# A change to a kernel

A Trainium2 kernel in Tile for eight cores. Each change is traced through the code before it is run; then its result is given, and at the end why.

## The inputs

From the reference program:

~~~python
D_MODEL = 1024
BATCH = 1
SEQ = 256
DEPTH = 2
N_A_LAYERS = DEPTH // 2
N_B_LAYERS = DEPTH - N_A_LAYERS
HGRN_HEADS = 8
HGRN_DK = D_MODEL // HGRN_HEADS
HGRN_DV = D_MODEL // HGRN_HEADS
HGRN_CHUNK = 64
DIFF_HEADS = 8
DIFF_DH = D_MODEL // (2 * DIFF_HEADS)
DIFF_DV = 2 * DIFF_DH
Q_BLOCK = 128
N_EXPERTS = 16
N_GROUPS = 4
EXPERTS_PER_GROUP = N_EXPERTS // N_GROUPS
TOP_K = 2
D_EXPERT = 512
MOE_BLOCK = 128
DEEPNORM_ALPHA = (2.0 * DEPTH) ** 0.25
DEEPNORM_BETA = (8.0 * DEPTH) ** -0.25
LN_EPS = 1e-5
RMS_EPS = 1e-6
kernel_name = "yoco_hgrn2_diffattn_grouped_moe"
_drawn_inputs = setup_float32
def setup_float32(seed: int = 0) -> dict:
    key = jax.random.key(0)
    ks = jax.random.split(key, 20)
    D = D_MODEL
    nrm = jax.random.normal
    f32 = jnp.float32
    d_a = HGRN_HEADS * HGRN_DK
    d_bq = 2 * DIFF_HEADS * DIFF_DH
    d_bv = DIFF_HEADS * DIFF_DV
    return {
        "x": nrm(ks[0], (BATCH, SEQ, D), f32),
        "a_w_in": nrm(ks[1], (N_A_LAYERS, D, 4 * d_a), f32) * D ** -0.5,
        "a_lb": nrm(ks[2], (N_A_LAYERS + 1, d_a), f32) * 0.1,
        "a_norm_g": 1.0 + 0.02 * nrm(ks[3], (N_A_LAYERS, HGRN_HEADS, HGRN_DV), f32),
        "a_w_out": nrm(ks[4], (N_A_LAYERS, d_a, D), f32) * d_a ** -0.5 * DEEPNORM_BETA,
        "kv_w": nrm(ks[5], (D, d_bq + d_bv), f32) * D ** -0.5,
        "b_w_q": nrm(ks[6], (N_B_LAYERS, D, d_bq), f32) * D ** -0.5,
        "b_lam": nrm(ks[7], (N_B_LAYERS, 4, DIFF_DH), f32) * 0.1,
        "b_subln_g": 1.0 + 0.02 * nrm(ks[8], (N_B_LAYERS, DIFF_DV), f32),
        "b_w_out": nrm(ks[9], (N_B_LAYERS, d_bv, D), f32) * d_bv ** -0.5 * DEEPNORM_BETA,
        "ln1_g": 1.0 + 0.02 * nrm(ks[10], (DEPTH, D), f32),
        "ln1_b": 0.02 * nrm(ks[11], (DEPTH, D), f32),
        "ln2_g": 1.0 + 0.02 * nrm(ks[12], (DEPTH, D), f32),
        "ln2_b": 0.02 * nrm(ks[13], (DEPTH, D), f32),
        "router_w": nrm(ks[14], (D, N_EXPERTS), f32) * D ** -0.5,
        "router_b": 0.01 * nrm(ks[15], (N_EXPERTS,), f32),
        "moe_w_gate": nrm(ks[16], (DEPTH, N_EXPERTS, D, D_EXPERT), f32) * D ** -0.5,
        "moe_w_up": nrm(ks[17], (DEPTH, N_EXPERTS, D, D_EXPERT), f32) * D ** -0.5,
        "moe_w_down": nrm(ks[18], (DEPTH, N_EXPERTS, D_EXPERT, D), f32) * D_EXPERT ** -0.5 * DEEPNORM_BETA,
    }
def setup_float32(seed=0):
    import zlib
    import numpy as np
    out = dict(_drawn_inputs(seed))
    spreads = {}
    factors = {'a_norm_g': 4.729, 'b_subln_g': 5.101}
    for name, (base, spread) in spreads.items():
        noise = np.random.default_rng([zlib.crc32(name.encode()), seed]).standard_normal(out[name].shape)
        drawn = base * np.exp(spread * noise) if base else spread * noise
        out[name] = __import__('jax').numpy.asarray(drawn.astype(out[name].dtype))
    for name, factor in factors.items():
        out[name] = (out[name] * factor).astype(out[name].dtype)
    return out
def setup_inputs():
    return {k: jnp.asarray(v).astype(jnp.bfloat16) for k, v in setup_float32(0).items()}
~~~

## The kernel

This version passes the check below. Parts that the changes do not touch are left out, as marked.

~~~python
import math
from concourse import mybir
import concourse.bass as bass
BF = mybir.dt.bfloat16
HF = mybir.dt.float16
F32 = mybir.dt.float32
AF = mybir.ActivationFunctionType
OP = mybir.AluOpType
AX = mybir.AxisListType
G = [list(range(8))]
ALL = ("core_a", "core_b", "hbm")
SYNC = mybir.DependencyInfo(mybir.DependencyClass.Sync, mybir.DependencyReason.DATA)
ET = mybir.EngineType
ALPHA = 4.0 ** 0.25
LAM_INIT = 0.8 - 0.6 * math.exp(-0.3)
P = 128
def input_shard_spec():
    return {
        "a_lb": (None, ALL),
        "a_norm_g": (None, ALL, None),
        "b_w_q": (None, None, ALL),
        "moe_w_gate": (None, ALL, None, None),
        "moe_w_up": (None, ALL, None, None),
        "moe_w_down": (None, ALL, None, None),
    }
def kernel(tc, ins, outs):
    nc = tc.nc
    from contextlib import ExitStack
    with ExitStack() as ctx:
# ... lines 30 to 36 stand in the diff
            cnt[0] += 1
            return pp.tile(shape, dt, tag="ps", name=f"ps{cnt[0]}")
        def sb(shape, dt=F32, name=None, bufs=1):
            cnt[0] += 1
# ... lines 41 to 75 stand in the diff
        wg = [wp.tile([P, 2, 8, 512], BF, name=f"wg{l}") for l in range(2)]
        wu = [wp.tile([P, 2, 8, 512], BF, name=f"wu{l}") for l in range(2)]
        wd = [wp.tile([P, 2, 4, 1024], BF, name=f"wd{l}") for l in range(2)]
        pending = []
        def queue_moe(l):
            for e in range(2):
                for w, n in ((wg, "moe_w_gate"), (wu, "moe_w_up")):
                    src = ins[n][l, e].rearrange("(kt p) f -> p kt f", p=P)
                    for h in range(2):
                        pending.append((w[l][:, e, h * 4:(h + 1) * 4], src[:, h * 4:(h + 1) * 4]))
            for e in range(2):
                src = ins["moe_w_down"][l, e].rearrange("(kt p) f -> p kt f", p=P)
# ... lines 88 to 93 left out
        queue_wo(wo_a, "a_w_out")
        queue_moe(0)
        pending.append((wqk[:, 0], ins["b_w_q"][0].rearrange("(kt p) c -> p kt c", p=P)))
        ksrc = ins["kv_w"].rearrange("(kt p) c -> p kt c", p=P)
        for j in range(2):
            pending.append((wqk[:, 1 + j], ksrc[:, :, bass.ds(pid_s * P + j * 1024, P)]))
        queue_wo(wo_b, "b_w_out")
        queue_moe(1)
        def load_next(n, after=None):
            for k in range(n):
                if not pending:
                    return
                dst, src = pending.pop(0)
# ... lines 107 to 113 stand in the diff
        V.memset(onesf[:], 1.0)
        GP.affine_select(out=idf[:], in_=onesf[:], pattern=[[-1, P]], compare_op=OP.is_equal, fill=0.0, base=0, channel_multiplier=1)
        V.tensor_copy(ident[:], idf[:])
        idh = cp.tile([P, P], HF, name="idh")
        V.tensor_copy(idh[:], idf[:])
        on128 = cp.tile([P, P], BF, name="on128")
        V.memset(on128[:], 1.0 / 128)
        on1024 = cp.tile([P, P], BF, name="on1024")
        V.memset(on1024[:], 1.0 / 1024)
        upf = cp.tile([P, P], F32, name="upf", tag="tmpf")
        GP.affine_select(out=upf[:], in_=onesf[:], pattern=[[1, P]], compare_op=OP.is_gt, fill=0.0, base=0, channel_multiplier=-1)
        cntm = cp.tile([P, P], HF, name="cntm")
        V.scalar_tensor_tensor(cntm[:], idf[:], 1000.0, upf[:], OP.mult, OP.add)
        oneh = cp.tile([P, P], HF, name="oneh")
# ... lines 128 to 130 left out
        iot = cp.tile([P, 256], HF, name="iot")
        V.tensor_copy(iot[:], iof[:])
        eps5 = cp.tile([P, 1], F32, name="eps5")
        V.memset(eps5[:], 1e-5)
        eps6 = cp.tile([P, 1], F32, name="eps6")
        V.memset(eps6[:], 1e-6)
        qz = cp.tile([P, 2, 256], HF, name="qz")
        V.memset(qz[:], 0.0)
        bd = cp.tile([P, P], F32, name="bd")
        GP.affine_select(out=bd[:], in_=onesf[:], pattern=[[1, P]], compare_op=OP.is_ge, fill=0.0, base=0, channel_multiplier=-1)
        V.memset(bd[0:64, 64:128], 0.0)
        cmf = cp.tile([P, P], F32, name="cmf", tag="tmpf")
        zf = cp.tile([P, P], F32, name="zf", tag="tmpz")
        V.memset(zf[:], 0.0)
        GP.affine_select(out=cmf[:], in_=zf[:], pattern=[[-1, P]], compare_op=OP.is_ge, fill=-1e30, base=0, channel_multiplier=1)
        cmask = cp.tile([P, P], BF, name="cmask")
        V.tensor_copy(cmask[:], cmf[:])
# ... lines 148 to 153 stand in the diff
        lb = cp.tile([P, 1], F32, name="lb")
# ... lines 155 to 161 stand in the diff
            V.tensor_copy(prm[:], prm_ps[:])
            lbm = cp.tile([P, 1], F32, name="lbm")
            V.tensor_tensor(lbm[:], prm[:, 64:65], prm[:, 65:66], OP.max)
            lbd = cp.tile([P, 2], F32, name="lbd")
            V.tensor_scalar(lbd[:], prm[:, 64:66], lbm[:], None, OP.subtract)
            lbe = cp.tile([P, 2], F32, name="lbe")
            S.activation(lbe[:], lbd[:], AF.Exp)
            lbs = cp.tile([P, 1], F32, name="lbs")
            V.tensor_tensor(lbs[:], lbe[:, 0:1], lbe[:, 1:2], OP.add)
            lbr = cp.tile([P, 1], F32, name="lbr")
            V.reciprocal(lbr[:], lbs[:])
            V.tensor_tensor(lb[:], lbe[:, 0:1], lbr[:], OP.mult)
# ... lines 174 to 179 stand in the diff
            V.tensor_tensor(lmp[:], li[:, :, 0, :], li[:, :, 1, :], OP.mult)
            lms = cp.tile([P, 2], F32, name="lms")
            V.tensor_reduce(lms[:], lmp[:], AX.X, OP.add)
            lme = cp.tile([P, 2], F32, name="lme")
# ... lines 184 to 190 stand in the diff
        for t in range(2):
            tp = ps([P, 8, P], BF)
            for kt in range(8):
                T.transpose(tp[:, kt], x_sb[:, t, kt * P:(kt + 1) * P], ident[:])
            V.tensor_copy(xT[:, 0:4, t * P:(t + 1) * P], tp[:, 0:4])
            S.copy(xT[:, 4:8, t * P:(t + 1) * P], tp[:, 4:8])
        def projT(w):
            o = ps([P, 256])
            for kt in range(8):
# ... lines 200 to 205 stand in the diff
        ef = sb([P, 256], F32, "ef")
        S.activation(ef[:], nf[:], AF.Exp)
        qps = projT(w_in[:, 0])
        L2 = sb([P, 256], F32, "L2")
        S.activation(L2[:], ef[:], AF.Ln, bias=1.0)
        L1 = sb([P, 256], F32, "L1")
        S.activation(L1[:], ef[:], AF.Ln, bias=1.0, scale=lb[:])
        lf = sb([P, 256], F32, "lf")
        V.tensor_tensor(lf[:], L1[:], L2[:], OP.subtract)
        u = sb([P, 256], F32, "u")
        GP.tensor_tensor(u[:], nf[:], L2[:], OP.subtract)
# ... lines 217 to 235 left out
        vps = ps([P, 2, P])
# ... lines 237 to 260 left out
        st = [None, kv[0], None, None]
# ... lines 262 to 265 left out
        S.copy(stb[1][:], kv[0][:])
        st[2] = sb([P, P], F32, "st2")
        s1 = sb([P, P], F32, "s1")
        V.tensor_copy(s1[:], kv[0][:])
        V.scalar_tensor_tensor(st[2][:], s1[:], e3[:, 1, 63:64], kv[1][:], OP.mult, OP.add)
        V.tensor_tensor(AT[:, 0], aps[0][:], bd[:], OP.mult)
        S.copy(stb[2][:], st[2][:])
        V.scalar_tensor_tensor(stb[3][:], st[2][:], e3[:, 2, 63:64], kv[2][:], OP.mult, OP.add)
        V.tensor_tensor(AT[:, 1], aps[1][:], bd[:], OP.mult)
        ng = sb([P, 256], F32, "ng")
        V.tensor_scalar(ng[:], gps[:], -1.0, 43.0, OP.mult, OP.min)
        eg = sb([P, 256], F32, "eg")
# ... lines 278 to 286 stand in the diff
            for n in (2 * t, 2 * t + 1):
                if n:
                    T.matmul(ops[:, n * 64:(n + 1) * 64], stb[n][:], q3T[:, n * 64:(n + 1) * 64], start=False, stop=True, skip_group_check=True)
        def head_norm(o, finish, mid=None):
            sq = sb([P, 256], BF, "sq")
            S.activation(sq[:], o[:], AF.Square)
            if mid:
                mid()
            ms = ps([P, 256])
            T.matmul(ms[:], on128[:], sq[:], start=True, stop=True)
            rs = sb([P, 256], F32, "rs")
            S.activation(rs[:], ms[:], AF.Ln, bias=eps6[:])
            S.activation(rs[:], rs[:], AF.Exp, scale=-0.5)
            finish(o, rs)
        onT = sp.tile([P, 256], HF, name="onT")
        og = sb([P, 256], F32, "og")
        def hgrn_gate():
            sg = sb([P, 256], F32, "sg")
            S.activation(sg[:], lg[:], AF.Exp, scale=-1.0)
            V.scalar_tensor_tensor(og[:], sg[:], prm[:, 66:67], ops[:], OP.mult, OP.mult)
        mark = [None]
# ... lines 308 to 432 stand in the diff
                    gp = ps([P, per, 2, C])
# ... lines 434 to 447 stand in the diff
                    uu = ps([P, 4, C])
                    for w, o in ((wg, g), (wu, uu)):
                        for ft in range(4):
                            for kt in range(8):
                                T.matmul(o[:, ft], w[l][:, e, kt, ft * P:(ft + 1) * P], xg[:, kt, e], start=(kt == 0), stop=(kt == 7))
                    sg = sb([P, 4, C], F32, "silu" + n, 2)
                    S.activation(sg[:], g[:], AF.Silu)
                    V.tensor_tensor(hT[:, e], uu[:], sg[:], OP.mult)
                    if e == 0:
                        nb = 1 if C == 64 else 2
                        cols = 2 * C // nb
                        ct = sb([cols, nb, P, 2], HF, "ct" + n)
                        ctp = ps([cols, nb, 2, P], HF)
                        for k in range(nb):
                            for t in range(2):
# ... lines 463 to 468 stand in the diff
                    for hh in range(2):
                        yp = ps([cols, 512])
                        for e in ((0, 1) if nb == 1 else (k,)):
                            o = yp[e * C:(e + 1) * C] if nb == 1 else yp[:]
                            for ft in range(4):
                                T.matmul(o, hT[:, e, ft], wd[l][:, e, ft, hh * 512:(hh + 1) * 512], start=(ft == 0), stop=(ft == 3))
                        if hh:
                            S.copy(Y[:, k, 512:], yp[:])
                        else:
                            V.tensor_copy(Y[:, k, :512], yp[:])
                ws = []
                for d0 in range(0, 8, 2):
                    cps = ps([P, 2, 256])
                    for j in range(2):
                        for k in range(nb):
                            T.matmul(cps[:, j], Y[:, k, (d0 + j) * P:(d0 + j + 1) * P], ct[:, k].rearrange("p q t -> p (q t)"), start=(k == 0), stop=(k == nb - 1))
                    if not first:
                        V.tensor_tensor(ysb[:, d0:d0 + 2], ysb[:, d0:d0 + 2], cps[:], OP.add)
                    elif (d0 // 2) % 2:
                        S.copy(ysb[:, d0:d0 + 2], cps[:])
                    else:
# ... lines 490 to 531 stand in the diff
            nk = P * (bq + 1)
            sc[bq] = ps([P, 2, nk])
# ... lines 534 to 541 stand in the diff
            nmx = sb([P, 2], F32, f"nmx{bq}")
            V.tensor_reduce(nmx[:], sc[bq][:], AX.X, OP.max, negate=True)
            pe[bq] = sb([P, 2, nk], F32, f"pe{bq}")
# ... lines 545 to 554 stand in the diff
            V.reciprocal(pr[:], pl[bq][:])
            pr1 = sb([P, 1], F32, f"pr1{bq}")
            V.tensor_tensor(pr1[:], pr[:, 1:2], nlam[:], OP.mult)
            a0 = sb([P, nk], F32, f"a0{bq}")
# ... lines 559 to 569 stand in the diff
            for kb in range(bq + 1):
                T.transpose(atp[bq][:, kb], a[bq][:, kb * P:(kb + 1) * P], idh[:])
        V.tensor_copy(aT[:, 1:3], atp[1][:])
        S.copy(aT[:, 0:1], atp[0][:])
        T.matmul(op2[:, P:256], v2[:, 0], aT[:, 1], start=True, stop=False, skip_group_check=True)
# ... lines 575 to 588 stand in the diff
~~~

## The check

Each version is built for the chip and then run in the instruction-level simulator with its race detector on. The run must end, and the outputs must be finite and agree with the reference within bounds. A version can fail by a data race, a semaphore race, a deadlock, NaN or inf, wrong values, a read of memory that it has not written, or a refusal by the build. The simulator fills memory that was never written with NaN and refuses most reads of bytes that still belong to an earlier tile. Tile gives a tile its slot at its first write; tiles of one tag take their slots in the order in which the code first writes them, while other ready work may be reordered; a deadlock over slots is found when the kernel is built.

## Change 1, to the kernel above

~~~diff
--- before.py
+++ after.py
@@ -30,7 +30,8 @@
         cp = ctx.enter_context(tc.sbuf_pool(name="const", bufs=1))
         wp = ctx.enter_context(tc.sbuf_pool(name="wts", bufs=1))
         sp = ctx.enter_context(tc.sbuf_pool(name="work", bufs=1))
-        pp = ctx.enter_context(tc.psum_pool(name="ps", bufs=8))
+        pp = ctx.enter_context(tc.psum_pool(name="ps", bufs=7))
+        wpp = ctx.enter_context(tc.psum_pool(name="psw", bufs=1))
         cnt = [0]
         cur = [sp]
         def ps(shape, dt=F32):
@@ -41,35 +42,40 @@
             return cur[0].tile(shape, dt, tag=name, name=name + f"_{cnt[0]}", bufs=bufs)
         ctx.enter_context(tc.manual_schedule(engines={ET.PE, ET.Activation, ET.DVE, ET.SP}))
         V, S, T, GP = nc.vector, nc.scalar, nc.tensor, nc.gpsimd
+        junk = cp.tile([P, 512], BF, name="junk")
+        V.memset(junk[:], 0.0)
+        wps = wpp.tile([P, 512], F32, name="wps")
+        def warm(n):
+            for _ in range(n):
+                T.matmul(wps[:], junk[:, 0:P], junk[:], start=True, stop=True)
         def exchange(out, in_, **kw):
             with tc.collective(replica_groups=G, shared_outs=[out], sems=1) as cc:
                 (r,) = cc.sems
                 inc = cc.remote_dma_broadcast_einops(out, in_, remote_sem=r, **kw)
                 cc.wait_inc(r, inc, acquire=[out])
         SET = "natural_log_exp_and_others"
-        S.preload_act_table_set(SET)
+        rows = cp.tile([P, P], BF, name="rows")
+        V.memset(rows[64:96, :], 0.0)
+        V.memset(rows[96:128, :], 0.0)
+        S.dma_start(out=rows[64:66, :], in_=ins["a_lb"][:, :])
+        S.dma_start(out=rows[66:67, :], in_=ins["a_norm_g"][0])
+        S.dma_start(out=rows[67:68, :], in_=ins["b_subln_g"][:, :])
+        for i, n in enumerate(("ln1_g", "ln1_b", "ln2_g", "ln2_b")):
+            S.dma_start(out=rows[i * 16:(i + 1) * 16, :], in_=ins[n].rearrange("l (dt p) -> (l dt) p", p=P))
+        rw = cp.tile([P, 8, 16], BF, name="rw")
+        S.dma_start(out=rw[:], in_=ins["router_w"].rearrange("(kt p) e -> p kt e", p=P))
+        rb = cp.tile([32, 16], BF, name="rb")
+        lam_in = cp.tile([P, 256], BF, name="lam_in")
+        gbr = cp.tile([32, 2, 1024], BF, name="gbr")
         pid_s = nc.sync.partition_id()
         pid_v = nc.vector.partition_id()
-        x_sb = wp.tile([P, 2, 1024], BF, name="x_sb")
-        w_in = wp.tile([P, 4, 8, P], BF, name="w_in")
+        x_sb = wp.tile([P, 2, 1024], BF, name="x_sb", tag="xs")
+        w_in = wp.tile([P, 4, 8, P], BF, name="w_in", tag="wi")
         for t in range(2):
             nc.sync.dma_start(out=x_sb[:, t], in_=ins["x"][0, t * P:(t + 1) * P, :])
         wsrc = ins["a_w_in"][0].rearrange("(kt p) c -> p kt c", p=P)
         for j in (1, 0, 2, 3):
             nc.sync.dma_start(out=w_in[:, j], in_=wsrc[:, :, bass.ds(pid_s * P + j * 1024, P)])
-        rows = cp.tile([P, P], BF, name="rows")
-        V.memset(rows[:], 0.0)
-        nc.gpsimd.dma_start(out=rows[64:66, :], in_=ins["a_lb"][:, :])
-        nc.gpsimd.dma_start(out=rows[66:67, :], in_=ins["a_norm_g"][0])
-        nc.gpsimd.dma_start(out=rows[67:68, :], in_=ins["b_subln_g"][:, :])
-        for i, n in enumerate(("ln1_g", "ln1_b", "ln2_g", "ln2_b")):
-            nc.gpsimd.dma_start(out=rows[i * 16:(i + 1) * 16, :], in_=ins[n].rearrange("l (dt p) -> (l dt) p", p=P))
-        rw = cp.tile([P, 8, 16], BF, name="rw")
-        rb = cp.tile([32, 16], BF, name="rb")
-        lam_in = cp.tile([P, 256], BF, name="lam_in")
-        nc.gpsimd.dma_start(out=rb[:], in_=ins["router_b"][:].partition_broadcast(32))
-        nc.gpsimd.dma_start(out=lam_in[:], in_=ins["b_lam"][0].flatten().partition_broadcast(P))
-        nc.gpsimd.dma_start(out=rw[:], in_=ins["router_w"].rearrange("(kt p) e -> p kt e", p=P))
         wo_a = wp.tile([P, 8, 1024], BF, name="wo_a", tag="wo")
         wo_b = wp.tile([P, 8, 1024], BF, name="wo_b", tag="wo")
         wqk = wp.tile([P, 3, 8, P], BF, name="wqk")
@@ -107,7 +113,8 @@
                 d = nc.sync.dma_start(out=dst, in_=src)
                 if after is not None and k == 0:
                     tc.add_manual_dep(d.ins, after.ins.name, SYNC, reason="weight loads stay behind the exchange")
-        load_next(5)
+        load_next(7)
+        S.preload_act_table_set(SET)
         idf = cp.tile([P, P], F32, name="idf")
         ident = cp.tile([P, P], BF, name="ident")
         onesf = cp.tile([P, P], F32, name="onesf")
@@ -148,6 +155,10 @@
         smask = cp.tile([P, 4, 64], F32, name="smask")
         V.memset(smask[:], 1.0)
         V.memset(smask[:, :, 0:1], 0.0)
+        GP.dma_start(out=rb[:], in_=ins["router_b"][:].partition_broadcast(32))
+        GP.dma_start(out=lam_in[:], in_=ins["b_lam"][0].flatten().partition_broadcast(P))
+        for i, n in enumerate(("ln2_g", "ln2_b")):
+            GP.dma_start(out=gbr[:, i], in_=ins[n][1].partition_broadcast(32))
         prm = cp.tile([P, P], F32, name="prm")
         def lnp(i, l):
             return prm[:, i * 16 + l * 8: i * 16 + l * 8 + 8]
@@ -155,7 +166,7 @@
         ln1mlb = cp.tile([P, 1], F32, name="ln1mlb")
         nlam = cp.tile([P, 1], F32, name="nlam")
         bg = cp.tile([P, 1], F32, name="bg")
-        rbf = cp.tile([32, 16], F32, name="rbf")
+        rbf = cp.tile([32, 4, 2, 4], F32, name="rbf")
         def gate_params():
             prm_ps = ps([P, P], BF)
             T.transpose(prm_ps[:], rows[:], ident[:])
@@ -174,6 +185,25 @@
             lbl = cp.tile([P, 1], F32, name="lbl")
             S.activation(lbl[:], lbs[:], AF.Ln)
             V.tensor_tensor(ln1mlb[:], lbd[:, 1:2], lbl[:], OP.subtract)
+        prma = cp.tile([P, P], F32, name="prma")
+        grw = cp.tile([P, 2, 8, 18], HF, name="grw")
+        brw = cp.tile([P, 2, 8, 16], HF, name="brw")
+        gwb = cp.tile([32, 2, 2, 16], F32, name="gwb")
+        dg = cp.tile([P, 8, P], BF, name="dg")
+        def router_params():
+            V.tensor_scalar(prma[:], prm[:], ALPHA, None, OP.mult)
+            for l in range(2):
+                V.memset(grw[:, l, :, 16:17], -1.0 / 1024)
+                V.memset(grw[:, l, :, 17:18], 1.0 / 1024)
+                V.tensor_tensor(grw[:, l, :, 0:16], rw[:], lnp(0, l).unsqueeze(2).broadcast_to([P, 8, 16]), OP.mult)
+                V.tensor_tensor(brw[:, l], rw[:], lnp(1, l).unsqueeze(2).broadcast_to([P, 8, 16]), OP.mult)
+            gp = ps([32, 2, 2, 16])
+            for l in range(2):
+                for kt in range(8):
+                    T.matmul(gp[:, l, 0], oneh[:, :32], grw[:, l, kt, 0:16], start=(kt == 0), stop=(kt == 7))
+                for kt in range(8):
+                    T.matmul(gp[:, l, 1], oneh[:, :32], brw[:, l, kt], start=(kt == 0), stop=(kt == 7))
+            V.tensor_copy(gwb[:], gp[:])
         def late_params():
             lmp = cp.tile([P, 2, 64], F32, name="lmp", tag="tmpz")
             li = lam_in[:].rearrange("p (a b d) -> p a b d", a=2, b=2)
@@ -184,7 +214,7 @@
             S.activation(lme[:], lms[:], AF.Exp)
             V.scalar_tensor_tensor(nlam[:], lme[:, 1:2], -LAM_INIT, lme[:, 0:1], OP.add, OP.subtract)
             V.tensor_scalar(bg[:], prm[:, 67:68], 1.0 - LAM_INIT, None, OP.mult)
-            V.tensor_copy(rbf[:], rb[:])
+            V.tensor_scalar(rbf[:], rb[:].rearrange("p (g j) -> p g j", g=4).unsqueeze(2).broadcast_to([32, 4, 2, 4]), 0.5, None, OP.mult)
         phase = tc.sbuf_pool(name="hgrn", bufs=1, reuse_waits="tile")
         cur[0] = phase.__enter__()
         xT = sb([P, 8, 256], BF, "xT")
@@ -200,6 +230,7 @@
                 T.matmul(o[:], w[:, kt], xT[:, kt, :], start=(kt == 0), stop=(kt == 7))
             return o
         gate_params()
+        router_params()
         fps = projT(w_in[:, 1])
         nf = sb([P, 256], F32, "nf")
         V.tensor_scalar(nf[:], fps[:], -1.0, 43.0, OP.mult, OP.min)
@@ -278,9 +309,6 @@
         S.activation(eg[:], ng[:], AF.Exp)
         lg = sb([P, 256], F32, "lg")
         S.activation(lg[:], eg[:], AF.Ln, bias=1.0)
-        xown = sp.tile([P, 8, 32], F32, name="xown")
-        V.tensor_copy(xown[:], xT[:, :, bass.ds(pid_v * 32, 32)])
-        late_params()
         ops = ps([P, 256])
         for t in range(2):
             T.matmul(ops[:, t * P:(t + 1) * P], v[:, t], AT[:, t], start=True, stop=False, skip_group_check=True)
@@ -308,125 +336,168 @@
         def fin_a(o, rs):
             mark[0] = V.tensor_tensor(onT[:], og[:], rs[:], OP.mult)
         head_norm(ops, fin_a, hgrn_gate)
-        load_next(3, after=mark[0])
+        load_next(5, after=mark[0])
+        xs = sb([P, 8, 32], F32, "xs")
+        V.tensor_scalar(xs[:], xT[:, :, bass.ds(pid_v * 32, 32)], ALPHA, None, OP.mult)
+        xhi = sp.tile([P, 8, 32], HF, name="xhi")
+        V.tensor_copy(xhi[:], xs[:])
+        xlo = sp.tile([P, 8, 32], HF, name="xlo")
+        V.tensor_tensor(xlo[:], xs[:], xhi[:], OP.subtract)
+        late_params()
         phase.__exit__(None, None, None)
         cur[0] = sp
-        def layer_norm(res, delta, i, l):
-            r = sb([P, 8, 32], F32, "r")
-            V.scalar_tensor_tensor(r[:], res[:], ALPHA, delta[:], OP.mult, OP.add)
-            s2 = sb([P, 8, 2, 32], BF, "s2")
-            S.activation(s2[:, :, 1, :], r[:], AF.Square)
-            V.tensor_copy(s2[:, :, 0, :], r[:])
+        def flat(t):
+            return t[:].rearrange("p a b -> p (a b)")
+        def res_start(hi, lo):
+            r = ps([P, 8, 32])
+            T.matmul(flat(r), idh[:], flat(hi), start=True, stop=False, skip_group_check=True)
+            T.matmul(flat(r), idh[:], flat(lo), start=False, stop=False, skip_group_check=True)
+            return r
+        def prep(r):
+            r16 = sb([P, 8, 32], HF, "r16", 2)
+            w = V.tensor_copy(r16[:], r[:])
+            sq = sb([P, 8, 32], BF, "rsq")
+            S.activation(sq[:], r[:], AF.Square)
+            return r16, sq, w
+        def tm_stats(r16, sq, l, ncol):
+            st = ps([32, 32])
+            for kt in range(8):
+                T.matmul(st[:, 18 - ncol:18], r16[:, kt], grw[:, l, kt, 18 - ncol:18], start=(kt == 0), stop=(kt == 7))
+            for kt in range(8):
+                T.matmul(st[:, 24:25], sq[:, kt], on1024[:, 0:1], start=(kt == 0), stop=(kt == 7))
+            return st
+        def tm_rstd(st):
+            mu = sb([32, 2], F32, "tmu")
+            V.tensor_copy(mu[:], st[:, 16:18])
+            v1 = sb([32, 1], F32, "v1")
+            V.tensor_scalar(v1[:], mu[:, 0:1], mu[:, 1:2], 1e-5, OP.mult, OP.add)
+            rst = sb([32, 1], F32, "rst")
+            S.activation(rst[:], st[:, 24:25], AF.Ln, bias=v1[:])
+            S.activation(rst[:], rst[:], AF.Exp, scale=-0.5)
+            return mu, rst
+        def bc_sums(r16, sq):
             mp = ps([P, 2, 32])
             for kt in range(8):
-                T.matmul(mp[:], on1024[:], s2[:, kt], start=(kt == 0), stop=(kt == 7))
-            m2 = sb([P, 32], F32, "m2")
-            S.activation(m2[:], mp[:, 0], AF.Square)
+                T.matmul(mp[:, 0], on1024[:], r16[:, kt], start=(kt == 0), stop=(kt == 7))
+            for kt in range(8):
+                T.matmul(mp[:, 1], on1024[:], sq[:, kt], start=(kt == 0), stop=(kt == 7))
+            return mp
+        def bc_lnvar(mp):
+            m = sb([P, 2, 32], F32, "bm")
+            V.tensor_copy(m[:], mp[:])
+            v2 = sb([P, 32], F32, "v2")
+            V.scalar_tensor_tensor(v2[:], m[:, 0], -1.0, m[:, 0], OP.mult, OP.mult)
+            V.scalar_tensor_tensor(v2[:], v2[:], 1e-5, m[:, 1], OP.add, OP.add)
+            lnv = sb([P, 32], F32, "lnv")
+            S.activation(lnv[:], v2[:], AF.Ln)
+            rb_ = sb([P, 32], F32, "rstdb", 2)
+            S.activation(rb_[:], lnv[:], AF.Exp, scale=-0.5)
+            return m, lnv, rb_
+        def late_ln(r, m, rb_, i, l):
             c = sb([P, 8, 32], F32, "c")
-            V.tensor_tensor(c[:], r[:], mp[:, 0:1, :].broadcast_to([P, 8, 32]), OP.subtract)
-            var = sb([P, 32], F32, "var")
-            V.tensor_tensor(var[:], mp[:, 1], m2[:], OP.subtract)
-            rstd = sb([P, 32], F32, "rstd")
-            S.activation(rstd[:], var[:], AF.Ln, bias=eps5[:])
-            S.activation(rstd[:], rstd[:], AF.Exp, scale=-0.5)
-            V.tensor_tensor(c[:], c[:], lnp(i, l).unsqueeze(2).broadcast_to([P, 8, 32]), OP.mult)
-            V.tensor_tensor(c[:], c[:], rstd[:].unsqueeze(1).broadcast_to([P, 8, 32]), OP.mult)
-            y = sb([P, 8, 32], F32, "y", 2)
-            yb = sb([P, 8, 32], HF, "yb")
-            bb = lnp(i + 1, l).unsqueeze(2).broadcast_to([P, 8, 32])
-            w = V.tensor_tensor(yb[:], c[:], bb, OP.add)
-            GP.tensor_tensor(y[:], c[:], bb, OP.add)
-            return y, yb, w
-        def out_proj(onT, wo):
+            V.tensor_tensor(c[:], r[:], m[:, 0:1, :].broadcast_to([P, 8, 32]), OP.subtract)
+            V.tensor_tensor(c[:], c[:], rb_[:].unsqueeze(1).broadcast_to([P, 8, 32]), OP.mult)
+            ga = prma[:, i * 16 + l * 8: i * 16 + l * 8 + 8]
+            ba = prma[:, i * 16 + 16 + l * 8: i * 16 + 16 + l * 8 + 8]
+            V.tensor_tensor(c[:], c[:], ga.unsqueeze(2).broadcast_to([P, 8, 32]), OP.mult)
+            V.tensor_tensor(c[:], c[:], ba.unsqueeze(2).broadcast_to([P, 8, 32]), OP.add)
+            hi = sb([P, 8, 32], HF, "hi", 2)
+            V.tensor_copy(hi[:], c[:])
+            lo = sb([P, 8, 32], HF, "lo", 2)
+            V.tensor_tensor(lo[:], c[:], hi[:], OP.subtract)
+            return hi, lo
+        def out_proj(onT, wo, hi, lo, nwarm):
             oall = sb([P, 8, 32], HF, "oall")
             exchange(oall[:], onT[:], rearrange="R p (S j) -> S p R j")
-            yp = ps([P, 8, 32])
+            r = res_start(hi, lo)
+            warm(nwarm)
             for dt in range(8):
                 for h in range(8):
-                    T.matmul(yp[:, dt], wo[:, h, dt * P:(dt + 1) * P], oall[:, h], start=(h == 0), stop=(h == 7))
-            return yp
-        def to_rows(yb):
-            tp = ps([32, 8, P], HF)
-            for kt in range(8):
-                T.transpose(tp[:, kt], yb[:, kt], idh[:])
-            rows_ = sb([32, 1024], HF, "xrow")
-            S.copy(rows_[:, 512:], tp[:, 4:].rearrange("p a b -> p (a b)"))
-            w = V.tensor_copy(rows_[:, :512], tp[:, :4].rearrange("p a b -> p (a b)"))
-            return rows_, w
-        def router(xb):
-            lp = ps([32, 16])
-            for kt in range(8):
-                T.matmul(lp[:], xb[:, kt], rw[:, kt], start=(kt == 0), stop=(kt == 7))
+                    T.matmul(r[:, dt], wo[:, h, dt * P:(dt + 1) * P], oall[:, h], start=False, stop=(h == 7), skip_group_check=True)
+            return r
+        def route(st, rst, nmr, l):
+            L1 = sb([32, 16], F32, "L1r")
+            V.scalar_tensor_tensor(L1[:], gwb[:, l, 0], nmr[:], gwb[:, l, 1], OP.mult, OP.add)
+            lg = sb([32, 16], F32, "lgr")
+            V.scalar_tensor_tensor(lg[:], st[:, 0:16], rst[:], L1[:], OP.mult, OP.add)
             nm = sb([32, 1], F32, "nm")
-            V.tensor_reduce(nm[:], lp[:], AX.X, OP.max, negate=True)
-            ee = sb([32, 16], F32, "ee")
+            V.tensor_reduce(nm[:], lg[:], AX.X, OP.max, negate=True)
+            ee = sb([32, 4, 2, 4], F32, "ee")
             es = sb([32, 1], F32, "es")
-            S.activation(ee[:], lp[:], AF.Exp, bias=nm[:], accum_out=es[:])
-            er = sb([32, 1], F32, "er")
-            V.reciprocal(er[:], es[:])
-            sel = sb([32, 4, 2, 2], F32, "sel")
-            V.scalar_tensor_tensor(sel[:].rearrange("p a b c -> p (a b c)"), ee[:], er[:], rbf[:], OP.mult, OP.add)
-            mx = sb([32, 4, 2], F32, "mx")
-            V.tensor_tensor(mx[:], sel[:, :, :, 0], sel[:, :, :, 1], OP.max)
-            sm = sb([32, 4, 2], F32, "sm")
-            V.tensor_tensor(sm[:], sel[:, :, :, 0], sel[:, :, :, 1], OP.add)
-            mm = sb([32, 4], F32, "mm")
-            V.tensor_tensor(mm[:], mx[:, :, 0], mx[:, :, 1], OP.add)
-            ss = sb([32, 4], F32, "ss")
-            V.tensor_tensor(ss[:], sm[:, :, 0], sm[:, :, 1], OP.max)
-            t2 = sb([32, 4], F32, "t2")
-            V.tensor_tensor(t2[:], mm[:], ss[:], OP.max)
+            S.activation(ee[:], lg[:].rearrange("p (g j) -> p g j", g=4).unsqueeze(2).broadcast_to([32, 4, 2, 4]), AF.Exp, bias=nm[:], accum_out=es[:])
+            return ee, es
+        def choose(ee, es):
+            sel = sb([32, 32], F32, "sel")
+            V.scalar_tensor_tensor(sel[:], rbf[:].rearrange("p a b c -> p (a b c)"), es[:], ee[:].rearrange("p a b c -> p (a b c)"), OP.mult, OP.add)
+            s_ = sel[:]
+            pr = sb([32, 4, 4, 3], F32, "prs")
+            first = bass.AP(s_.tensor, s_.offset, [s_.ap[0], (8, 4), (1, 4), (0, 3)])
+            other = bass.AP(s_.tensor, s_.offset + 1, [s_.ap[0], (8, 4), (1, 4), (1, 3)])
+            V.tensor_tensor(pr[:], first, other, OP.add)
+            pm = sb([32, 16], F32, "pm")
+            V.tensor_reduce(pm[:], pr[:].rearrange("p g j d -> p (g j) d"), AX.X, OP.max)
             gm = sb([32, 1], F32, "gm")
-            V.tensor_reduce(gm[:], t2[:], AX.X, OP.max)
-            pen = sb([32, 4], F32, "pen")
-            V.tensor_scalar(pen[:], t2[:], gm[:], -1e30, OP.is_lt, OP.mult)
-            selm = sb([32, 16], F32, "selm")
-            V.tensor_tensor(selm[:].rearrange("p (g j) -> p g j", g=4), sel[:].rearrange("p a b c -> p a (b c)"), pen[:].unsqueeze(2).broadcast_to([32, 4, 4]), OP.add)
-            top = sb([32, 8], F32, "top")
-            V.max(top[:], selm[:])
+            V.tensor_reduce(gm[:], pr[:].rearrange("p g j d -> p (g j d)"), AX.X, OP.max)
             wv = sb([32, 16], F32, "wv")
             ws = sb([32, 1], F32, "ws")
-            V.scalar_tensor_tensor(wv[:], selm[:], top[:, 1:2], ee[:], OP.is_ge, OP.mult, accum_out=ws[:])
+            V.scalar_tensor_tensor(wv[:].rearrange("p (g j) -> p g j", g=4), pm[:].rearrange("p (g j) -> p g j", g=4), gm[:], ee[:, :, 0], OP.is_ge, OP.mult, accum_out=ws[:])
             wr = sb([32, 1], F32, "wr")
             V.reciprocal(wr[:], ws[:])
             comb = sb([32, 16], F32, "comb")
             w = V.tensor_scalar(comb[:], wv[:], wr[:], None, OP.mult)
             return comb, w
-        def moe(xb, l, C, loads):
+        def ln_moe(r, l, C, loads, mid=None, late_moe=None):
             phase = tc.sbuf_pool(name="moe", bufs=1, reuse_waits="tile")
+            r16, sq, _ = prep(r)
+            warm(2)
             cur[0] = phase.__enter__()
-            xrow, wrow = to_rows(xb)
             xall = sb([P, 2, 1024], HF, "xall")
             call = sb([P, 2, 2], F32, "call")
+            xrow = sb([32, 1024], HF, "xrow")
+            st = tm_stats(r16, sq, l, 18)
+            tp = ps([32, 8, P], HF)
+            for kt in range(8):
+                T.transpose(tp[:, kt], r16[:, kt], idh[:])
+            mp = bc_sums(r16, sq)
+            mu, rst = tm_rstd(st)
+            nmr = sb([32, 1], F32, "nmr")
+            V.tensor_tensor(nmr[:], mu[:, 0:1], rst[:], OP.mult)
+            tpf = tp[:].rearrange("p a b -> p (a b)")
+            S.activation(xrow[:, :448], tpf[:, :448], AF.Identity, bias=nmr[:], scale=rst[:])
+            ee, es = route(st, rst, nmr, l)
+            wrow = V.tensor_scalar(xrow[:, 448:], tpf[:, 448:], rst[:], nmr[:], OP.mult, OP.add)
             with tc.collective(replica_groups=G, shared_outs=[xall[:], call[:]], sems=2) as cc:
                 r0, r1 = cc.sems
                 i0 = cc.remote_dma_broadcast_einops(xall[:], xrow[:], remote_sem=r0, repeat="R (p t) d -> S (R p) t d", sizes={"t": 2})
                 load_next(loads[0], after=wrow)
-                comb, wcomb = router(xb)
-                S.preload_act_table(AF.Silu)
+                comb, wcomb = choose(ee, es)
                 i1 = cc.remote_dma_broadcast_einops(call[:], comb[:], remote_sem=r1, rearrange="R (p t) (S e) -> S (R p) t e", sizes={"t": 2, "e": 2})
                 load_next(loads[1], after=wcomb)
                 cc.wait_inc(r0, i0, acquire=[xall[:]])
                 cc.wait_inc(r1, i1, acquire=[call[:]])
+            m, lnv, rb_ = bc_lnvar(mp)
+            S.preload_act_table(AF.Silu)
+            warm(loads[3])
             mask = sb([P, 2, 2], HF, "mask")
             V.tensor_scalar(mask[:], call[:], 0.0, None, OP.is_gt)
-            pos = ps([P, 2, 2])
+            pos = ps([P, 3, 2])
             T.matmul(pos[:, 0], cntm[:], mask[:, 0], start=True, stop=True, skip_group_check=True)
             T.matmul(pos[:, 1], cntm[:], mask[:, 1], start=True, stop=False, skip_group_check=True)
             T.matmul(pos[:, 1], oneh[:], mask[:, 0], start=False, stop=True, skip_group_check=True)
-            cn = ps([P, 2])
-            T.matmul(cn[:], oneh[:], mask[:, 0], start=True, stop=False)
-            T.matmul(cn[:], oneh[:], mask[:, 1], start=False, stop=True)
+            T.matmul(pos[:, 2], oneh[:], mask[:, 0], start=True, stop=False, skip_group_check=True)
+            T.matmul(pos[:, 2], oneh[:], mask[:, 1], start=False, stop=True, skip_group_check=True)
             ysb = sb([P, 8, 256], HF, "ysb")
-            poss = sb([P, 2, 2], F32, "poss")
+            poss = sb([P, 3, 2], F32, "poss")
+            V.tensor_copy(poss[:], pos[:])
+            ci = sb([P, 1], mybir.dt.int32, "ci")
+            keep = {}
+            gam, bet = lnp(0, l), lnp(1, l)
             def round_(off, C, first):
                 n = str(C)
                 sl = sb([P, 2, 2, C], HF, "sl" + n)
                 for t in range(2):
                     for e in range(2):
-                        V.tensor_scalar(sl[:, t, e], iot[:, off:off + C], (pos if first else poss)[:, t, e:e + 1], None, OP.is_equal)
-                if first:
-                    V.tensor_copy(poss[:], pos[:])
+                        V.tensor_scalar(sl[:, t, e], iot[:, off:off + C], poss[:, t, e:e + 1], None, OP.is_equal)
                 per = 512 // (2 * C)
                 xg = sb([P, 8, 2, C], HF, "xg" + n)
                 for d0 in range(0, 8, per):
@@ -434,14 +505,21 @@
                     for j in range(per):
                         for t in range(2):
                             T.matmul(gp[:, j], xall[:, t, (d0 + j) * P:(d0 + j + 1) * P], sl[:, t], start=(t == 0), stop=(t == 1))
-                    if (d0 // per) % 2:
-                        S.copy(xg[:, d0:d0 + per], gp[:])
-                    else:
-                        V.tensor_copy(xg[:, d0:d0 + per], gp[:])
+                    for j in range(per):
+                        k = d0 + j
+                        if k % 2:
+                            S.activation(xg[:, k], gp[:, j], AF.Identity, bias=bet[:, k:k + 1], scale=gam[:, k:k + 1])
+                        else:
+                            V.tensor_scalar(xg[:, k], gp[:, j], gam[:, k:k + 1], bet[:, k:k + 1], OP.mult, OP.add)
                 wsl = sb([P, 2, 2, C], HF, "wsl" + n)
                 for t in range(2):
                     for e in range(2):
                         V.tensor_scalar(wsl[:, t, e], iot[:, off:off + C], poss[:, t, e:e + 1], call[:, t, e:e + 1], OP.is_equal, OP.mult)
+                if first:
+                    cm = sb([P, 1], F32, "cm")
+                    V.tensor_reduce(cm[:], poss[:, 2], AX.X, OP.max)
+                    V.tensor_copy(ci[:], cm[:])
+                    keep["res"] = late_ln(r, m, rb_, 0, l)
                 hT = sb([P, 2, 4, C], HF, "hT" + n)
                 for e in range(2):
                     g = ps([P, 4, C])
@@ -463,6 +541,7 @@
                                 T.transpose(ctp[:, k, t], wsl[:, t].rearrange("p e c -> p (e c)")[:, k * cols:(k + 1) * cols], idh[:])
                             V.tensor_copy(ct[:, k].rearrange("p q t -> p t q"), ctp[:, k])
                 if first:
+                    keep["over"] = nc.values_load(ci[0:1, 0:1], min_val=0, max_val=256)
                     S.preload_act_table_set(SET)
                 Y = sb([cols, nb, 1024], HF, "Y" + n)
                 for k in range(nb):
@@ -490,42 +569,95 @@
                         ws.append(V.tensor_copy(ysb[:, d0:d0 + 2], cps[:]))
                 return ws
             ws = round_(0, C, True)
-            if globals().get("OVERFLOW", True):
-                cm = sb([P, 1], F32, "cm")
-                V.tensor_reduce(cm[:], cn[:], AX.X, OP.max)
-                ci = sb([P, 1], mybir.dt.int32, "ci")
-                V.tensor_copy(ci[:], cm[:])
-                over = nc.values_load(ci[0:1, 0:1], min_val=0, max_val=256)
-                with tc.If(over > C):
-                    for off in range(C, 256, C):
-                        round_(off, min(C, 256 - off), False)
+            with tc.If(keep["over"] > C):
+                for off in range(C, 256, C):
+                    round_(off, min(C, 256 - off), False)
+            S.preload_act_table_set(SET)
             yall = sb([P, 8, 8, 32], HF, "yall")
             exchange(yall[:], ysb[:], rearrange="R p k (S j) -> S p R k j")
             load_next(loads[2], after=ws[-1])
-            yr = ps([P, 8, 32])
+            if mid:
+                mid()
+            r = res_start(*keep["res"])
+            warm(loads[4])
             for R in range(8):
-                T.matmul(yr[:], idh[:], yall[:, R], start=(R == 0), stop=(R == 7))
+                T.matmul(flat(r), idh[:], yall[:, R].rearrange("p a b -> p (a b)"), start=False, stop=(R == 7), skip_group_check=True)
             phase.__exit__(None, None, None)
             cur[0] = sp
-            return yr
-        x1, x1b, _ = layer_norm(xown, out_proj(onT, wo_a), 0, 0)
-        x2, x2b, w2 = layer_norm(x1, moe(x1b, 0, 64, (1, 20, 0)), 2, 0)
-        x2all = sb([P, 8, 8, 32], HF, "x2all")
-        exchange(x2all[:], x2b[:], repeat="R p k j -> S p R k j")
-        load_next(40)
-        def proj2(w):
-            o = ps([P, 256])
-            for kt in range(8):
-                T.matmul(o[:], w[:, kt], x2all[:, :, kt, :], start=(kt == 0), stop=(kt == 7))
-            return o
+            return r
+        wz = wp.tile([P, 3, 8, P], HF, name="wz", tag="wi")
+        cwb = cp.tile([1, 2, 384], HF, name="cwb")
+        def attn_weights():
+            g2 = lnp(2, 0)
+            V.tensor_scalar(prm[:, 96:104], g2, 0.125, None, OP.mult)
+            for j in range(3):
+                gg = prm[:, 96:104] if j == 0 else g2
+                V.tensor_tensor(wz[:, j], wqk[:, j], gg.unsqueeze(2).broadcast_to([P, 8, P]), OP.mult)
+            cw = ps([1, 384])
+            for kt in range(8):
+                T.matmul(cw[:], oneh[:, 0:1], wz[:, :, kt, :], start=(kt == 0), stop=(kt == 7))
+            S.copy(cwb[:, 0], cw[:])
+        def attn_bias():
+            cb = ps([1, 384])
+            for kt in range(8):
+                T.matmul(cb[:], b2h[:, kt:kt + 1], wqk[:, :, kt, :], start=(kt == 0), stop=(kt == 7))
+            S.activation(cwb[:, 1, 0:P], cb[:, 0:P], AF.Copy, scale=0.125)
+            S.copy(cwb[:, 1, P:], cb[:, P:])
+        b2h = cp.tile([P, 8], HF, name="b2h")
+        V.tensor_copy(b2h[:], lnp(3, 0))
+        r1 = out_proj(onT, wo_a, xhi, xlo, 4)
+        r2 = ln_moe(r1, 0, 64, (1, 4, 4, 3, 4), attn_weights)
+        r16, sq, w16 = prep(r2)
+        rall = wp.tile([P, 8, 256], HF, name="rall", tag="xs")
+        sall = cp.tile([1, 3, 256], HF, name="sall")
+        st16 = cp.tile([1, 3, 32], HF, name="st16")
+        with tc.collective(replica_groups=G, shared_outs=[rall[:], sall[:]], sems=2) as cc:
+            q0, q1 = cc.sems
+            i0 = cc.remote_dma_broadcast_einops(rall[:].rearrange("p k (r j) -> p k r j", r=8), r16[:], remote_sem=q0, repeat="R p k j -> S p k R j")
+            load_next(1, after=w16)
+            mp = bc_sums(r16, sq)
+            m, lnv, rb_ = bc_lnvar(mp)
+            S.activation(st16[:, 0], lnv[0:1], AF.Exp, scale=-0.5)
+            V.tensor_scalar(st16[:, 1], m[0:1, 0], -1.0, None, OP.mult)
+            wst = S.activation(st16[:, 2], lnv[0:1], AF.Exp, scale=0.5)
+            i1 = cc.remote_dma_broadcast_einops(sall[:].rearrange("p k (r j) -> p k r j", r=8), st16[:], remote_sem=q1, repeat="R p k j -> S p k R j")
+            load_next(7, after=wst)
+            xres = late_ln(r2, m, rb_, 2, 0)
+            cc.wait_inc(q0, i0, acquire=[rall[:]])
+            cc.wait_inc(q1, i1, acquire=[sall[:]])
+        attn_bias()
         phase = tc.sbuf_pool(name="attn", bufs=1, reuse_waits="tile")
         cur[0] = phase.__enter__()
-        qp = proj2(wqk[:, 0])
+        def srow(k):
+            return sall[:, k]
+        def proj2(j):
+            o = ps([P, 256])
+            for kt in range(8):
+                T.matmul(o[:], wz[:, j, kt], rall[:, kt, :], start=(kt == 0), stop=False)
+            return o
+        def proj2_end(o, j):
+            for k in range(2):
+                T.matmul(o[:], cwb[:, k, j * P:(j + 1) * P], srow(1 + k), start=False, stop=(k == 1))
+        qp = proj2(0)
+        kp = proj2(1)
+        rbc = ps([P, 256])
+        T.matmul(rbc[:], oneh[0:1, :], srow(0), start=True, stop=True)
+        proj2_end(qp, 0)
+        proj2_end(kp, 1)
+        rbs = sb([P, 256], F32, "rbs")
+        S.copy(rbs[:], rbc[:])
         for c in range(2):
-            S.activation(qz[c * 64:(c + 1) * 64, c], qp[c * 64:(c + 1) * 64], AF.Copy, scale=0.125)
-        kp = proj2(wqk[:, 1])
+            V.tensor_tensor(qz[c * 64:(c + 1) * 64, c], qp[c * 64:(c + 1) * 64], rbs[c * 64:(c + 1) * 64], OP.mult)
         kT = sb([P, 256], HF, "kT")
-        V.tensor_copy(kT[:], kp[:])
+        V.tensor_tensor(kT[:], kp[:], rbs[:], OP.mult)
+        vps = ps([P, 2, P])
+        rcol = ps([P, 2])
+        for t in range(2):
+            for kt in range(8):
+                T.matmul(vps[:, t], rall[:, kt, t * P:(t + 1) * P], wz[:, 2, kt], start=(kt == 0), stop=False)
+            for k in range(2):
+                T.matmul(vps[:, t], sall[:, 1 + k, t * P:(t + 1) * P], cwb[:, k, 2 * P:], start=False, stop=(k == 1))
+            T.matmul(rcol[:, t:t + 1], sall[:, 0, t * P:(t + 1) * P], oneh[0:1, 0:1], start=True, stop=True)
         sc = [None, None]
         pe = [None, None]
         for bq in (1, 0):
@@ -534,8 +666,6 @@
             for c in range(2):
                 T.matmul(sc[bq][:, c], qz[:, c, bq * P:(bq + 1) * P], kT[:, :nk], start=True, stop=False, skip_group_check=True)
                 T.matmul(sc[bq][:, c, bq * P:], ident[:], cmask[:], start=False, stop=True, skip_group_check=True)
-        vtp = proj2(wqk[:, 2])
-        a = [None, None]
         pl = [None, None]
         for bq in (1, 0):
             nk = P * (bq + 1)
@@ -545,10 +675,12 @@
             pl[bq] = sb([P, 2], F32, f"pl{bq}")
             for c in range(2):
                 S.activation(pe[bq][:, c], sc[bq][:, c], AF.Exp, bias=nmx[:, c:c + 1], accum_out=pl[bq][:, c:c + 1])
-        vT = sb([P, 256], HF, "vT")
-        S.copy(vT[:], vtp[:])
-        atp = {}
-        aT = sb([P, 3, P], HF, "aT")
+        rcs = sb([P, 2], F32, "rcs")
+        V.tensor_copy(rcs[:], rcol[:])
+        v2 = sb([P, 2, P], HF, "v2")
+        for t in range(2):
+            S.activation(v2[:, t], vps[:, t], AF.Copy, scale=rcs[:, t:t + 1])
+        a = [None, None]
         for bq in (1, 0):
             nk = P * (bq + 1)
             pr = sb([P, 2], F32, f"pr{bq}")
@@ -559,11 +691,8 @@
             V.tensor_scalar(a0[:], pe[bq][:, 0], pr[:, 0:1], None, OP.mult)
             a[bq] = sb([P, nk], HF, f"a{bq}")
             V.scalar_tensor_tensor(a[bq][:], pe[bq][:, 1], pr1[:], a0[:], OP.mult, OP.add)
-        vp = ps([P, 2, P], HF)
-        for t in range(2):
-            T.transpose(vp[:, t], vT[:, t * P:(t + 1) * P], idh[:])
-        v2 = sb([P, 2, P], HF, "v2")
-        S.copy(v2[:], vp[:])
+        warm(8)
+        aT = sb([P, 3, P], HF, "aT")
         op2 = ps([P, 256])
         atp = [ps([P, bq + 1, P], HF) for bq in range(2)]
         for bq in (1, 0):
@@ -575,14 +704,35 @@
         T.matmul(op2[:, P:256], v2[:, 1], aT[:, 2], start=False, stop=True, skip_group_check=True)
         T.matmul(op2[:, 0:P], v2[:, 0], aT[:, 0], start=True, stop=True, skip_group_check=True)
         onT2 = sp.tile([P, 256], HF, name="onT2")
-        head_norm(op2, lambda o, rs: V.scalar_tensor_tensor(onT2[:], rs[:], bg[:], o[:], OP.mult, OP.mult))
+        def fin_b(o, rs):
+            mark[0] = V.scalar_tensor_tensor(onT2[:], rs[:], bg[:], o[:], OP.mult, OP.mult)
+        head_norm(op2, fin_b)
+        load_next(40, after=mark[0])
         phase.__exit__(None, None, None)
         cur[0] = sp
-        x3, x3b, _ = layer_norm(x2, out_proj(onT2, wo_b), 0, 1)
-        x4, x4b, _ = layer_norm(x3, moe(x3b, 1, 96, (0, 0, 0)), 2, 1)
-        orow, _ = to_rows(x4b)
-        oall = sb([P, 2, 1024], HF, "xall")
-        exchange(oall[:], orow[:], repeat="R (p t) d -> S (R p) t d", sizes={"t": 2})
-        obf = sb([P, 2, 1024], BF, "obf")
-        V.tensor_copy(obf[:], oall[:])
-        nc.sync.dma_start(out=outs[0][0].rearrange("(q t) d -> q t d", t=2), in_=obf[:])
+        def tail_weights():
+            for kt in range(8):
+                V.tensor_scalar(dg[:, kt], ident[:], lnp(2, 1)[:, kt:kt + 1], None, OP.mult)
+        r3 = out_proj(onT2, wo_b, *xres, 4)
+        r4 = ln_moe(r3, 1, 96, (0, 0, 0, 3, 4), tail_weights)
+        r16, sq, _ = prep(r4)
+        st = tm_stats(r16, sq, 1, 2)
+        mu, rst = tm_rstd(st)
+        dmu = sb([32, 32], HF, "dmu")
+        V.tensor_scalar(dmu[:], idf[:32, :32], mu[:, 0:1], None, OP.mult)
+        rg = [ps([32, 512]) for h in range(2)]
+        for h in range(2):
+            for k in range(4):
+                T.matmul(rg[h][:, k * P:(k + 1) * P], r16[:, h * 4 + k], dg[:, h * 4 + k], start=(k == 0), stop=False, skip_group_check=True)
+            T.matmul(rg[h][:], dmu[:], gbr[:, 0, h * 512:(h + 1) * 512], start=False, stop=True, skip_group_check=True)
+        orow = [sb([32, 512], BF, f"orow{h}") for h in range(2)]
+        oall = [sb([P, 2, 512], BF, f"oall{h}") for h in range(2)]
+        orr = outs[0][0].rearrange("(q t) d -> q t d", t=2)
+        with tc.collective(replica_groups=G, shared_outs=[oall[0][:], oall[1][:]], sems=2) as cc:
+            for h in range(2):
+                V.scalar_tensor_tensor(orow[h][:], rg[h][:], rst[:], gbr[:, 1, h * 512:(h + 1) * 512], OP.mult, OP.add)
+                cc.remote_dma_broadcast_einops(oall[h][:], orow[h][:], remote_sem=cc.sems[h], repeat="R (p t) d -> S (R p) t d", sizes={"t": 2})
+            for h in range(2):
+                cc.wait_inc(cc.sems[h], 16, acquire=[oall[h][:]])
+        for h in range(2):
+            nc.sync.dma_start(out=orr[:, :, h * 512:(h + 1) * 512], in_=oall[h][:])
~~~

### Trace

1. Hunks in order.
- PSUM pool "ps" goes from 8 to 7 slots; new pool "psw" has 1 slot (`wps`).
- `junk` and `warm` are added. `rows`, `rw` loads move to the ACT queue; `x_sb`, `w_in` get tags "xs", "wi".
- Loads 5→7; the `rb`, `lam_in` and new `gbr` loads go to GP. `rbf` becomes [32,4,2,4].
- New `router_params`: `prma`, `grw`, `brw`, `gwb`.
- `xown` becomes `xhi`/`xlo`; `late_params` moves later.
- Layer norm is folded into `prep`, `tm_stats`, `bc_sums`, `late_ln`; the residual enters PSUM through `res_start`; router and MoE are rewritten.
- `pos` has 3 rows; gain and bias are applied after the gather; `values_load` comes earlier.
- `wz` (tag "wi"), `rall` (tag "xs"), `sall`; attention uses rank-1 corrections; the tail has two broadcasts with literal waits of 16.

2. Banks. 7+1 = 8, and the Trainium skill gives 8 PSUM banks of 2 KiB. `wps` is 512 fp32, one bank; `tp` [32,8,128] fp16 is 2048 B; `rg[h]` is 2048 B; `sc[1]` [P,2,256] fp32 is 2048 B. `wps` is only written, by PE in queue order, from the zeroed `junk`. This closes.

3. Do 7 slots deadlock? In `ln_moe` the long holder is `r`, released by `late_ln`. With C=96, per = 512//192 = 2, so four `gp` tiles come before `late_ln`. `st`, `tp`, `mp`, `pos` are released by DVE/ACT reads earlier in queue order, so only `r` stays held while `gp` tiles recycle six others. That relies on slots being taken from the free ones, which is how Tile allocates. With strict rotation, `r`, `st`, `tp`, `mp`, `pos`, two `gp` fill 7 and the third `gp` would need `r`; free-pool allocation closes this. In attention `qp`, `kp`, `rbc`, `vps`, `rcol`, `sc[1]`, `sc[0]` are 7, and `op2` follows releases of `qp`, `kp`, `rbc` that need nothing later. The hgrn middle is left out, but visible reads of `kv`, `aps` and `gps` do not depend on `ops`.

4. `rows`: memsets cover 64–127, four DMAs of 16 cover 0–63, and DMAs to 64–67 follow the memset as tracked WAW. `prm` is therefore written whole. `attn_weights` overwrites `prm[:, 96:104]`, which only transposed zero rows; the other users read columns below 68. Closed.

5. Are weights issued before their readers? Visible pending order: `wo_a`, MoE 0, three `wqk`, `wo_b`, MoE 1. Calls issue 7, 12 (second call), 13, 17, then 21 before `attn_weights`. The piece counts of `queue_wo` and of `moe_w_down` are left out. With halves (2) and whole experts (2) the sums are 2+8+2 = 12 and 15 with `wqk`; with 4 and 4, 16 and 19. Either fits 17 and 21. `wo_b` shares a slot with `wo_a` and may land after `out_proj`'s reads, which precede `loads[0]` in code. `load_next(40)` empties the rest before `wo_b` is read.

6. Shared slots. `wz` (6144 B) takes `w_in`'s 8192; its last reads are in the hgrn projections. `rall` is 8·256·2 = 4096 B, equal to `x_sb`, whose transposes ended in phase one. Remote arrival is ordered by `shared_outs=[rall[:], sall[:]]` in the collective. Closed.

7. Space, since weights are large. Weights: 4096+8192+16384+6144+3·32768 = 133120. Const: about 22400, with the left-out `iof` taken as 1024. Work: `onT`, `onT2`, `xhi`, `xlo` 2048; `r16`, `rsq`, `oall` 2048; statistics and `late_ln` 3840; tail about 6304; total 14240. MoE with C=96 and its 64 remainder: `xall`/`call`/`xrow` 6176, router smalls 1056, `bc_lnvar` 768, `mask`/`ysb`/`poss`/`ci`/`cm` 4224, `late_ln` 3072, `sl`/`wsl` 2560, `xg` 5120, `hT` 2560, silu 5120, `ct` 1536, `Y` 6144, `yall` 4096: 42432. The sum is 212192 against about 212,800, the about 208 KiB usable that the Trainium skill gives. It fits by about 600 B, so this is a real risk resting partly on a left-out line.

8. PSUM groups. `res_start` starts `r` with one start over all 256 columns; `lo`, then `out_proj` or the eight `yall` matmuls, add with start=False. In `rg[h]`, k=0 starts and k=1..3 meet cleared bits and overwrite, as the Trainium skill describes for `has_written`; then `dmu` adds everywhere. In `st`, `gp` of `router_params`, `pos`, `vps`, `rcol` each group ends before the next start in that bank, and a start clears bits, not data. Closed.

9. Norm algebra. Column 16 gives −mean and 17 gives +mean, so `v1` = −mean²+eps and `rst` follows. `nmr` = −mean·rstd. Logits are st·rst + gwb0·nmr + gwb1, the expansion of (r−mean)·rstd·g+b times `rw`. `gwb` sums over 128 partitions with `oneh`. `xrow` is normalized; `gam`, `bet` follow the one-hot gather. Empty slots become `bet`, finite, and their `ct` rows are zero.

10. `choose`. `ee` repeats each group twice, so `es` is 2S, and `rbf` is halved: sel = S·(p+b). `other` peaks at 1+24+3+2 = 30, inside 32. For j=3 the partners are copies of 0, 1, 2. `pm[j] >= gm` keeps exactly the best pair of the best group, since addition commutes bitwise. The same choice as the old top two. Weights come from unbiased `ee`, normalized by `ws`. Closed.

11. Attention. `wz` carries ln2's gain (0.125 folded in for q), `cwb[:,0]` sums it, `cwb[:,1]` is bias times `wqk` with the same 0.125. `sall` holds rstd, −mean, std, so (r·z − mean·Σz + std·Σbw)·rstd is right. `qz`, `kT` read one PSUM input each; `v2` scales tokens by `rcs`. `xres` sits in work tags untouched until `out_proj(onT2, ...)`.

12. Overflow. `ci` is written from `poss[:, 2]` before `values_load`, which precedes the `If`. The `If` rounds read `poss`, `call`, `xall`, all still live. The table set is reloaded after the `If`.

13. Tail waits: `cc.wait_inc(cc.sems[h], 16, ...)` replaces the returned increment. Is 16 the full count from eight senders? The printed code shows no returned value. 16 engines shared by eight destinations would be 2 per sender, 16 in all, but nothing printed proves it; if it were larger, the store would race. Each half has its own semaphore. The output arithmetic, rst·(r·g − mean·g)+b, is right, and `gbr` is loaded for layer 1.

14. Weighing: no certain fault. Risks are the literal 16, the margin of about 600 B and the slots around `r`. The riskiest new access is the remote write of `rall` over `x_sb`, closed by `shared_outs=[rall[:], sall[:]]` and the acquire waits. The forecast is a pass.

Verdict before the run: it passes the check (chance of passing: 69 in 100).

### Result

The version passed the check.

## Why change 1 passed

A near version read memory that it had not written, or went out of bounds:

~~~text
concourse.bass_interp.WorkerFailure: Worker process crashed during simulation: 1 (exit code 1), 2 (exit code 1), 3 (exit code 1), 4 (exit code 1), 5 (exit code 1), 6 (exit code 1), 7 (exit code 1), 8 (exit code 1)
Worker 1 raised RuntimeError: Attempt to read data for sbuf tensor wd1_149 (id: 22) accessed memory that's uninitialized
(The other workers' errors are in this exception's `raised`, and on stderr.)
~~~

From that version to this one:

~~~diff
--- before.py
+++ after.py
@@ -708,5 +708,5 @@
             mark[0] = V.scalar_tensor_tensor(onT2[:], rs[:], bg[:], o[:], OP.mult, OP.mult)
         head_norm(op2, fin_b)
-        load_next(5, after=mark[0])
+        load_next(40, after=mark[0])
         phase.__exit__(None, None, None)
         cur[0] = sp
~~~

The place that could most easily have broken is the count of queued weight loads. `queue_moe(1)` puts the layer-1 expert weights last in `pending`, with the `wd` pieces behind `wg` and `wu`. `load_next(n)` issues only what it pops, and whatever stays in `pending` is never loaded.

The printed calls before the attention tail are `load_next(7)`, `load_next(5, after=mark[0])`, the layer-0 `loads` of 1, 4 and 4, then `load_next(1, after=w16)` and `load_next(7, after=wst)`: 29 pieces. The layer-1 call passes `(0, 0, 0, 3, 4)`, so its MoE issues none. The last chance is therefore the call after `head_norm(op2, fin_b)`. With `load_next(40, after=mark[0])` the loop runs until `if not pending: return`, so every piece is issued.

The near version had 5 there, 34 in all. Its run stopped with "sbuf tensor wd1_149 ... uninitialized": at least one `wd[1]` piece was still queued when the down-projection matmul read `wd[l][:, e, ft, ...]`. The exact number of pieces is not printed, since part of `queue_moe` is left out. The rule, that a tile must be written before it is read, comes from the check and the message.

On a chip. No chip run of this version is shown, and a pass in the simulator leaves that open.

The trace in hindsight. The forecast was right. Step 5 decided it: "`load_next(40)` empties the rest", though it tied this only to `wo_b` and did not name `wd[1]`, the tile the near run faulted on. Its piece counts rest on left-out lines.

Step 13 left open whether 16 is the full count. It is: `repeat=` pushes, 8 senders adding 2 each, and the later reads of `oall[h]` wait for it.

Step 3's claim about free slots and step 7's margin of about 600 B rest partly on left-out lines; the clean build settles that neither failed, not the exact margin. The sums 12, 17 and 21 recount correctly. One statement in step 4 is false as written: that the other users of `prm` read columns below 68. `V.tensor_scalar(prma[:], prm[:], ALPHA, None, OP.mult)` reads all 128 columns. It does no harm: that read comes before `attn_weights` in code, and `late_ln` uses only columns of `prma` below 64.

To carry over. When a change re-deals a queue of weight loads over several counted calls, add up the counts and confirm that the last call before the first read of the last queued tile drains the queue.
